# A change to a kernel

A Trainium2 kernel in Tile. Each change is traced through the code before it is run; then its result is given, and at the end why.

## The inputs

From the reference program:

~~~python
D_MODEL = 2048
BATCH = 1
SEQ = 512
DEPTH = 1
HEAD_DIM = 128
N_HEADS = D_MODEL // HEAD_DIM
N_HEADS_A = N_HEADS // 2
N_HEADS_B = N_HEADS - N_HEADS_A
WIDTH_A = N_HEADS_A * HEAD_DIM
WIDTH_B = N_HEADS_B * HEAD_DIM
DIL_CONFIGS = ((128, 1), (512, 4), (2048, 16))
DIL_BLOCK = 128
NSA_KV_GROUPS = 2
NSA_HPG = N_HEADS_B // NSA_KV_GROUPS
KV_WIDTH_B = NSA_KV_GROUPS * HEAD_DIM
CMP_BLOCK = 32
CMP_STRIDE = 16
CMP_HIDDEN = 2 * HEAD_DIM
SEL_BLOCK = 64
SEL_TOP_N = 16
SEL_FORCED_LOCAL = 2
SEL_Q_CHUNK = 64
FORCE_BONUS = 1.0e3
WIN_SIZE = 512
WIN_BLOCK = 128
N_GATES = 3
FFN_HIDDEN = -(-(8 * D_MODEL) // (3 * 256)) * 256
RMS_EPS = 1e-6
NEG_INF = -1e30
COL_SIZES = (WIDTH_A, WIDTH_A, WIDTH_A,
             WIDTH_B,
             KV_WIDTH_B, KV_WIDTH_B,
             KV_WIDTH_B, KV_WIDTH_B,
             KV_WIDTH_B, KV_WIDTH_B,
             N_HEADS_B * N_GATES)
P_IN = sum(COL_SIZES)
kernel_name = "hybrid_dilated_nsa_swiglu_block"
def setup_inputs(seed: int = 0) -> dict:
    key = jax.random.key(seed)
    ks = jax.random.split(key, 20)
    f32 = jnp.float32
    nrm = lambda k, shape, fan_in: jax.random.normal(k, shape, f32) * (fan_in ** -0.5)
    gain = lambda k, shape: 1.0 + 0.02 * jax.random.normal(k, shape, f32)
    return {
        "x": jax.random.normal(ks[0], (BATCH, SEQ, D_MODEL), f32),
        "norm1_g": gain(ks[1], (DEPTH, D_MODEL)),
        "w_in": nrm(ks[2], (DEPTH, D_MODEL, P_IN), D_MODEL),
        "cmp_pe_k": 0.1 * jax.random.normal(ks[3], (DEPTH, CMP_BLOCK, HEAD_DIM), f32),
        "cmp_w1_k": nrm(ks[4], (DEPTH, CMP_BLOCK * HEAD_DIM, CMP_HIDDEN), CMP_BLOCK * HEAD_DIM),
        "cmp_w2_k": nrm(ks[5], (DEPTH, CMP_HIDDEN, HEAD_DIM), CMP_HIDDEN),
        "cmp_pe_v": 0.1 * jax.random.normal(ks[6], (DEPTH, CMP_BLOCK, HEAD_DIM), f32),
        "cmp_w1_v": nrm(ks[7], (DEPTH, CMP_BLOCK * HEAD_DIM, CMP_HIDDEN), CMP_BLOCK * HEAD_DIM),
        "cmp_w2_v": nrm(ks[8], (DEPTH, CMP_HIDDEN, HEAD_DIM), CMP_HIDDEN),
        "grp_norm_a": gain(ks[9], (DEPTH, WIDTH_A)),
        "grp_norm_b": gain(ks[10], (DEPTH, WIDTH_B)),
        "w_out": nrm(ks[11], (DEPTH, WIDTH_A + WIDTH_B, D_MODEL), WIDTH_A + WIDTH_B),
        "norm2_g": gain(ks[12], (DEPTH, D_MODEL)),
        "w_gate": nrm(ks[13], (DEPTH, D_MODEL, FFN_HIDDEN), D_MODEL),
        "w_up": nrm(ks[14], (DEPTH, D_MODEL, FFN_HIDDEN), D_MODEL),
        "w_down": nrm(ks[15], (DEPTH, FFN_HIDDEN, D_MODEL), FFN_HIDDEN),
        "final_g": gain(ks[16], (D_MODEL,)),
    }
def setup_inputs(seed=0):
    import zlib
    import numpy as np
    out = dict(_drawn_inputs(seed))
    spreads = {}
    factors = {'norm1_g': 2.71,
     'cmp_pe_k': 8.0,
     'grp_norm_a': 15.389,
     'grp_norm_b': 15.802,
     'norm2_g': 5.2,
     'final_g': 8.433,
     'cmp_pe_v': 3.109}
    for name, (base, spread) in spreads.items():
        noise = np.random.default_rng([zlib.crc32(name.encode()), seed]).standard_normal(out[name].shape)
        drawn = base * np.exp(spread * noise) if base else spread * noise
        out[name] = __import__('jax').numpy.asarray(drawn.astype(out[name].dtype))
    for name, factor in factors.items():
        out[name] = (out[name] * factor).astype(out[name].dtype)
    return out
~~~

## The kernel

This version passes the check below. Parts that the changes do not touch are left out, as marked.

~~~python
import math
from collections import deque
from contextlib import ExitStack
import numpy as np
import concourse.bass as bass
import concourse.tile as tile
from concourse import mybir
from concourse._compat import with_exitstack
F32 = mybir.dt.float32
F32R = mybir.dt.float32r
AF = mybir.ActivationFunctionType
OP = mybir.AluOpType
S = 512
D = 2048
KB = D // 128
HD = 128
NH = 8
# ... lines 18 to 24 stand in the diff
TWO = 2
AHEAD = (1, 2)
CLOSE = (1, 2, 3, 4)
OFF_QA, OFF_KA, OFF_VA, OFF_QB = 0, 1024, 2048, 3072
OFF_KC, OFF_VC, OFF_KS, OFF_VS, OFF_KW, OFF_VW, OFF_G = 4096, 4352, 4608, 4864, 5120, 5376, 5632
SM_G1, SM_G2, SM_GF, SM_GA, SM_GB, SM_PK, SM_PV = 0, 16, 32, 48, 56, 64, 96
NSM = 128
NCMP = 31
MH, ML, WH, WL = 32, 32, 16, 16
W1_AFTER = {"ks": (0, 0), "kw": (0, 3), "vs": (4, 3), "vw": (3, 3)}
def plan():
    p = [("c", u) for u in range(8)]
    n = 0
    for name in ("ks", "kw", "vs", "vw"):
        for half in range(2):
            p.append(("in", name, 0, half))
            for _ in range(W1_AFTER[name][half]):
                p.append(("w1", n))
                n += 1
    for j in range(NH):
        if j == 4:
            for name in ("ks", "kw", "vs", "vw"):
                for half in range(2):
                    p.append(("in", name, 1, half))
        for name in ("qb", "qa", "ka", "va"):
            for half in range(2):
                p.append(("in", name, j, half))
# ... lines 52 to 57 stand in the diff
@with_exitstack
def block_kernel(ctx: ExitStack, tc: tile.TileContext, xt, wst, wdn, smalls, wg, w2c, bias, ident_in, out):
    nc = tc.nc
    ctx.enter_context(tc.manual_schedule())
    units = plan()
    pe, act, dve, pool_e, sp = nc.tensor, nc.scalar, nc.vector, nc.gpsimd, nc.sync
# ... lines 64 to 69 stand in the diff
    ident = base.tile([128, 128], F32, name="ident")
    ones = base.tile([128, 128], F32, name="ones")
    slot = {x: base.tile([128, KB * S + 64], F32R, name="a" + x) for x in "hl"}
    ah = slot["h"][:, MH:MH + KB * S].rearrange("p (a b) -> p a b", b=S)
    al = slot["l"][:, ML:ML + KB * S].rearrange("p (a b) -> p a b", b=S)
    dve.memset(ones, 1.0)
    act.activation(ident[:, :1], ones[:, :1], AF.Copy)
    warm = ps.tile([128, 512], F32, tag="misc", name="warm")
# ... lines 78 to 151 stand in the diff
        while i and lag[i - 1][0] > pos["half"] + n:
            i -= 1
        lag.insert(i, (pos["half"] + n, f))
    def flush():
        while lag:
            lag.popleft()[1]()
    def run_unit(subs):
        for k in range(0, len(subs), 4):
            h, l = next_half()
            for s in range(4):
                o, mh, ml, st, sp_ = subs[k + s]
                mm3(o, h[:, 128 * s:128 * s + 128], l[:, 128 * s:128 * s + 128], mh, ml, st, sp_)
                if s % 2:
                    side_hook[0]()
    class Rsqrt:
        def __init__(self, cols, width, eps=None):
            nt = len(cols)
            p = ps.tile([128, 512], F32, tag="misc", name="prs")
            for t, accs in enumerate(cols):
                for i, acc in enumerate(accs):
                    pe.matmul(p[:, 32 * t:32 * t + 32], acc, ones[:, :32], start=(i == 0), stop=(i == len(accs) - 1))
            rs = base.tile([128, 8, 8], F32, tag="rs", name="rs", bufs=2)
            self.rs = rs
            self.v, self.y, self.z = v, y, z = rs[:, 0, :nt], rs[:, 1, :nt], rs[:, 2, :nt]
            if eps is None:
                dve.tensor_scalar(v, p[:, :32 * nt:32], 1.0 / width, EPS, op0=OP.mult, op1=OP.add)
            else:
                dve.scalar_tensor_tensor(v, p[:, :32 * nt:32], 1.0 / width, eps, op0=OP.mult, op1=OP.add)
            act.activation(y, v, AF.Sqrt)
            dve.reciprocal(y, y)
            dve.scalar_tensor_tensor(z, y, -0.5, v, op0=OP.mult, op1=OP.mult)
            dve.tensor_tensor(z, z, y, op=OP.mult)
            dve.scalar_tensor_tensor(y, z, 1.5, y, op0=OP.add, op1=OP.mult)
        def invert(self):
            dve.tensor_tensor(self.z, self.v, self.y, op=OP.mult)
            dve.tensor_scalar(self.v, self.v, EPS, None, op0=OP.mult)
    class Spread:
        def __init__(self, col, on_act=False):
            self.n = col.shape[-1]
            self.r = base.tile([128, 512], F32, tag="r", name="r", bufs=2)
            for t in range(self.n):
                r = self.r[:, 128 * t:128 * t + 128]
                if on_act:
                    act.activation(r, ident, AF.Copy, scale=col[:, t:t + 1])
                else:
                    dve.tensor_scalar(r, ident, col[:, t:t + 1], None, op0=OP.mult)
        def __call__(self, copy=True, tag="misc", bufs=1):
            pb = ps.tile([128, 512], F32, tag=tag, name="prb", bufs=bufs)
            for t in range(self.n):
                c = slice(128 * t, 128 * t + 128)
                pe.matmul(pb[:, c], ones, self.r[:, c], start=True, stop=True)
            if not copy:
                return pb
            act.activation(self.r[:, :128 * self.n], pb[:, :128 * self.n], AF.Copy)
            return self.r
    def tokens(*accs):
        return [[a[:, 128 * t:128 * t + 128] for a in accs] for t in range(accs[0].shape[-1] // 128)]
# ... lines 209 to 305 left out
        p = ps.tile([128, 4, 128], F32, tag="misc", name="pgt")
# ... lines 307 to 312 left out
    def w1_unit(n):
# ... lines 314 to 318 left out
        for k in range(2):
            h, l = next_half()
            for a in range(2):
                q = 4 * i + 2 * k + a
                v, r = divmod(q, 16)
                wh, wl = h[:, 256 * a:256 * a + 256], l[:, 256 * a:256 * a + 256]
# ... lines 325 to 330 left out
        pt = ps.tile([128, 512], F32, tag="misc", name="phidt")
# ... lines 332 to 345 left out
        p2 = ps.tile([128, 512], F32, tag="misc", name="pcmp")
# ... lines 347 to 364 left out
    def evac(p, tag, scale=None, keep=False):
# ... lines 366 to 370 left out
        ph, pl = (MH, ML) if tag[0] == "k" else (WH, WL)
# ... lines 372 to 381 left out
        p = ps.tile([128, 512], F32, tag="misc", name="pv")
# ... lines 383 to 394 left out
    class Att:
        def __init__(self, kind, q, k, v, bias_t, gate, o, first, last, done=None):
            self.kind, self.q, self.k, self.v, self.bias = kind, q, k, v, bias_t
            self.gate, self.o, self.first, self.last, self.done = gate, o, first, last, done
            self.e = {}
            self.s_steps = [self.cmp_s] if kind == "cmp" else [lambda: self.s([3]), lambda: self.s([2]),
                                                               lambda: self.s([1, 0])]
            self.t_steps = [self.cmp_t, self.cmp_pv] if kind == "cmp" else [
                lambda: self.t([3]), lambda: self.t([2]), lambda: self.t([1, 0]), self.pv]
# ... lines 404 to 411 left out
        def s(self, tiles):
            p = ps.tile([128, 512], F32, tag="sc", name="psc", bufs=2)
            e = late["pool"].tile([128, 128 * sum(t + 1 for t in tiles)], F32, tag=f"e{tiles[0]}", name="e")
            st = late["pool"].tile([128, 4], F32, tag="st", name="st", bufs=4)
# ... lines 416 to 436 left out
        def t(self, tiles):
# ... lines 438 to 445 left out
            for t in tiles:
                src = p[:, 128 * o:128 * (o + t + 1)].rearrange("p (b q) -> p b q", q=128)
# ... lines 448 to 466 left out
        def cmp_s(self):
            p = ps.tile([128, 512], F32, tag="sc", name="psc", bufs=2)
            e = late["pool"].tile([128, 4, 32], F32, tag="ec", name="ec")
            e3 = late["e3"]
            st = late["pool"].tile([128, 16], F32, tag="stc", name="stc", bufs=2)
# ... lines 472 to 486 left out
        def cmp_t(self):
# ... lines 488 to 490 left out
            src = p.rearrange("p (b q) -> p b q", q=128)
# ... lines 492 to 502 left out
        for _ in range(2):
# ... lines 504 to 543 left out
    class V:
        def __init__(self, x=None):
            self.x = x
# ... lines 547 to 552 left out
        def f(p):
            act.activation(osb[:, i, :], p, AF.Copy)
            a = acc[:, grp, :]
            if first_acc[grp]:
                act.activation(a, p, AF.Square)
                first_acc[grp] = False
            else:
                t = tmp("osq")
                act.activation(t, p, AF.Square)
                pool_e.tensor_tensor(a, a, t, op=OP.add)
        return f
    def proj_block(upto=None):
        return ps.tile([128, 512], F32, tag="proj", name="pp", bufs=2)
    kv = {}
    n1 = 0
# ... lines 568 to 592 left out
    late["pool"] = attn.enter_context(tc.tile_pool(name="attn2", bufs=1))
# ... lines 594 to 599 left out
    for _ in range(2):
        queue.appendleft(lambda: next(comp[1], None))
    side_hook[0] = step
    for j in range(NH):
# ... lines 604 to 613 left out
        queue.append(Att("cmp", q, kc[:, 32 * g:32 * g + 32],
                         V(et_h[:96, 7 + 3 * g, :]), bb, 3 * j, o, True, False))
        queue.append(Att("sel", q, kv["ks"], kv["vs"], bb, 3 * j + 1, o, False, False))
        queue.append(Att("win", q, kv["kw"], kv["vw"], bb, 3 * j + 2, o, False, True, head_done(8 + j, 1)))
# ... lines 618 to 623 left out
            in_unit(p, half)
        k = evac(p, "ka")
        v = V()
        queue.append(Att("dil", q, k, v, ba, None, {}, True, True, head_done(j, 0)))
        p = proj_block()
        for half in range(2):
            in_unit(p, half)
            if j == NH - 1 and half == 0:
                cur["late"] = 1
                for i in range(8):
# ... lines 634 to 724 stand in the diff
        run_unit([(p, ah[:, c + k, :], al[:, c + k, :], k == 0, k == 7) for k in range(8)])
        return p
    rest = {}
    def close_attention():
        side_hook[0] = lambda: None
        def norms():
            r = rest["r"] = Rsqrt(tokens(acc[:, 0, :]) + tokens(acc[:, 1, :]), NH * HD)
            r.invert()
        def turn_a():
            rest["a"] = Spread(rest["r"].z[:, :4])
        def turn_q():
            r = rest["r"]
            rest["a"] = rest["a"](False, "o")
            dve.tensor_tensor(r.z[:, 4:], r.y[:, 4:], r.z[:, :4], op=OP.mult)
            rest["q"] = Spread(r.z[:, 4:])
        def close():
            rest["q"] = rest["q"]()
            attn.close()
            ffn = rest["ffn"] = ctx.enter_context(tc.tile_pool(name="ffn", bufs=1))
            for name in ("B11", "T1", "B21", "T4"):
                for x in "hl":
                    slot[name + x] = ffn.tile([128, 2048 + 64], F32R, name=name + x)
# ... lines 747 to 752 stand in the diff
                later(nb // 2, lambda nb=nb, p=p: add_b(nb, p))
        for i in range(8):
            later(i // 2, lambda i=i: split_act(8 + i, osb[:, i, :], sm[:, SM_GA + i:SM_GA + i + 1]))
        for n, f in zip(CLOSE, (norms, turn_a, turn_q, close)):
            later(n, f)
    def last_steps():
        step()
        if idle():
            close_attention()
    def add_b(nb, p):
        h = rest["hs"][:, nb, :]
        dve.tensor_tensor(h, h, rest["a"], op=OP.mult)
        dve.tensor_tensor(p, p, rest["q"], op=OP.mult)
        dve.tensor_tensor(h, h, p, op=OP.add)
    side_hook[0] = last_steps
    term = {}
    pab = []
    first = [ps.tile([128, 512], F32, tag="proj", name="pab", bufs=2) for _ in range(2)]
    run_unit([(first[n], ah[:, 4 * k + s, :], al[:, 4 * k + s, :], k == 0 and s == 0, k == 1 and s == 3)
              for k in range(2) for n in range(2) for s in range(4)])
    pab.extend(enumerate(first))
    for nb in range(2, KB):
        while "hs" not in rest and (nb == 4 and not idle() or nb == 2 and (queue or cur["s"])):
            step()
        p = out_unit(1, ("proj", "sc", "t")[nb // 2 % 3])
# ... lines 778 to 781 left out
    rab, hs, ffn = rest["r"], rest["hs"], rest["ffn"]
    for i, name in enumerate(("T3", "T2", "B22")):
        term[name] = tuple(a[:, 4 * i:4 * i + 4, :].rearrange("p a (b c) -> p (a b) c", c=256) for a in (ah, al))
    def ft(name="ft"):
        return ffn.tile([128, S], F32, tag="ft", name=name, bufs=2)
    sacc = ft("sacc")
    LO, HI = slice(0, 256), slice(256, 512)
    def gain2(nb):
        return sm[:, SM_G2 + nb:SM_G2 + nb + 1]
    def high(name, n, src, gain=1.0):
        act.activation(term[name][0][:, n, :], src, AF.Copy, scale=gain)
    def low(name, n, src, gain=None):
        h, l = (a[:, n, :] for a in term[name])
        if gain is None:
            dve.tensor_tensor(l, src, h.bitcast(F32), op=OP.subtract)
        else:
            dve.scalar_tensor_tensor(l, src, gain, h.bitcast(F32), op0=OP.mult, op1=OP.subtract)
    def terms(nb):
        h, k, n = hs[:, nb, :], hs[:, nb % 8, :], nb % 8
        g, gk = gain2(nb), gain2(nb % 8)
        sq = ps.tile([128, S], F32, tag="sc", name="sq", bufs=2)
        t = ps.tile([128, S], F32, tag="t", name="tm", bufs=2)
        def stt(o, a, b, op):
            dve.scalar_tensor_tensor(o, a, b, t[:, LO] if op != OP.bypass else t[:, HI], op0=OP.mult, op1=op)
        def sums():
            if nb:
                dve.tensor_tensor(sacc, sacc, sq, op=OP.add)
        def squares():
            act.activation(sq if nb else sacc, h, AF.Square)
        if nb < 8:
            def s1():
                dve.tensor_tensor(t[:, LO], h[:, LO], h[:, HI], op=OP.subtract)
                squares()
                high("B11", n, h[:, LO], g)
                high("T1", n, t[:, LO], g)
            def s2():
                sums()
                low("B11", n, h[:, LO], g)
                low("T1", n, t[:, LO], g)
            return [s1, s2]
        def s1():
            squares()
            act.activation(t[:, LO], k[:, HI], AF.Copy, scale=gk)
            high("B21", n, h[:, LO], g)
        def s2():
            dve.scalar_tensor_tensor(t[:, LO], h[:, HI], g, t[:, LO], op0=OP.mult, op1=OP.subtract)
            sums()
            low("B21", n, h[:, LO], g)
            high("T3", n, t[:, LO])
# ... lines 831 to 843 stand in the diff
        p = out_unit(0)
        later(0, lambda nb=nb, p=p: dve.tensor_tensor(hs[:, nb, :], hs[:, nb, :], p, op=OP.add))
        for i, f in enumerate(terms(nb)):
            later(i + 1, f)
    for n in range(8):
# ... lines 849 to 953 stand in the diff
        sqt = ft("sqt")
        eps = st["rs2"].v
        w = {}
        sq = deque()
        def scaled(r, nb, n, th):
            h = hs[:, nb:nb + n, (LO, HI)[th]]
            o = h
            if th:
                if nb % 4 == 0:
                    st["o"] = wp.tile([128, 1024], F32, tag="raw", name="scaled", bufs=LA)
                o = st["o"].rearrange("p (a b) -> p a b", b=256)[:, nb % 4:nb % 4 + n, :]
            dve.tensor_tensor(o, h, r[:, None, :256].to_broadcast([128, n, 256]), op=OP.mult)
            sp.dma_start(out[th, :, nb:nb + n, :], o)
        def square(nb, th):
            c = (LO, HI)[th]
            h = hs[:, nb, c]
            if nb == 0:
                act.activation(sacc[:, c], h, AF.Square)
            else:
                t = sqt[:, (LO, HI)[nb % 2]]
                act.activation(t, h, AF.Square)
                if nb < KB - 1:
                    (dve if nb > 12 else pool_e).tensor_tensor(sacc[:, c], sacc[:, c], t, op=OP.add)
            act.activation(h, h, AF.Copy, scale=sm[:, SM_GF + nb:SM_GF + nb + 1])
        r = None
        for th in range(2):
            c = (LO, HI)[th]
            for nb in range(KB):
                p = ps.tile([128, 512], F32, tag=("proj", "sc", "t")[nb % 3], name="pl", bufs=2)
                if not th:
                    w[nb] = next_half()
                wh, wl = w[nb]
# ... lines 986 to 1006 left out
        r = Spread(r.y)(False)
# ... lines 1008 to 1011 left out
def _constants():
    ident = np.eye(128, dtype=np.float32)
    slopes = 2.0 ** (-8.0 * np.arange(1, 17) / 16.0)
    p = np.arange(128)[:, None]
    r = p - (np.arange(512)[None, :] - 384)
    mult = ((r <= 128).astype(np.float64) + (r % 4 == 0) + (r % 16 == 0)) * (r >= 0)
    logm = np.where(mult > 0, np.log(np.maximum(mult, 1)), 0.0)
    t = 128 * np.arange(4)[None, :, None] + p[:, :, None]
    rc = t - (16 * np.arange(32)[None, None, :] + 31)
    bias = np.zeros((16, 128, 640), np.float32)
    for j in range(8):
        sa, sb = slopes[2 * j], slopes[2 * j + 1]
        bias[j, :, :512] = np.where(mult > 0, sa * r - logm, BIG)
        bias[8 + j, :, :512] = np.where(r >= 0, sb * r, BIG)
        bias[8 + j, :, 512:] = np.where(rc >= 0, sb * rc, BIG).reshape(128, 128)
    return ident, bias
def _layout(a):
    x = np.asarray(a["x"])[0]
    xt = np.ascontiguousarray(x.T).reshape(16, 128, 512)
    units = plan()
# ... lines 1032 to 1037 stand in the diff
    for i, u in enumerate(units):
        if u[0] == "c":
            b = w_in[256 * u[1]:256 * u[1] + 256, OFF_KC:OFF_KC + 512].reshape(2, 128, 512).transpose(1, 0, 2)
        elif u[0] == "w1":
            s, n = divmod(u[1], 8)
            b = w1[s][512 * n:512 * n + 512].reshape(4, 128, 256).transpose(1, 0, 2)
        elif u[0] == "in":
# ... lines 1045 to 1055 stand in the diff
        sm[:, off:off + n] = np.asarray(a[k]).reshape(n, 128).T
    for off, k in ((SM_PK, "cmp_pe_k"), (SM_PV, "cmp_pe_v")):
        sm[:, off:off + 32] = np.asarray(a[k])[0].T
    wg = np.ascontiguousarray(w_in[:, OFF_G:OFF_G + 24].reshape(16, 128, 24).transpose(1, 0, 2))
    w2 = np.stack([np.asarray(a[k])[0].reshape(2, 128, 128) for k in ("cmp_w2_k", "cmp_w2_v")])
    w2 = np.ascontiguousarray(w2.reshape(4, 128, 128).transpose(1, 0, 2))
    ident, bias = _constants()
    return {"xt": xt, "wst": wst, "wdn": wdn, "smalls": sm, "wg": wg, "w2c": w2, "bias": bias, "ident_in": ident}
_OUT = (2, 128, KB, 256)
def kernel(**inputs):
    import concourse.bacc as _bacc
# ... lines 1067 to 1071 left out
    for name, a in laid.items():
        arrays[f"in_{name}_dram"] = a
        args.append(nc.dram_tensor(f"in_{name}_dram", a.shape, mybir.dt.from_np(a.dtype),
                                   kind="ExternalInput").ap())
    args.append(nc.dram_tensor("out_0_dram", _OUT, F32, kind="ExternalOutput").ap())
# ... lines 1077 to 1079 left out
    y = r.results[0]["out_0_dram"].reshape(_OUT)
    y = y.transpose(0, 3, 2, 1)
    return np.ascontiguousarray(y.reshape(1, S, D))
~~~

## The check

Each version is built for the chip and then run in the instruction-level simulator with its race detector on. The run must end, and the outputs must be finite and agree with the reference within bounds. A version can fail by a data race, a semaphore race, a deadlock, NaN or inf, wrong values, a read of memory that it has not written, or a refusal by the build. The simulator fills memory that was never written with NaN and refuses most reads of bytes that still belong to an earlier tile. Tile gives a tile its slot at its first write; tiles of one tag take their slots in the order in which the code first writes them, while other ready work may be reordered; a deadlock over slots is found when the kernel is built. The race detector takes semaphore waits and drains, with what follows from them, as order. Queue order serves between TensorE's matmuls and transposes, except in the row-tile case below; on another engine it does not order a compute instruction's write after an earlier compute instruction's read, whatever the distance. It also counts as data races, when nothing orders them, two engines on one PSUM bank and 32-partition quadrant, reads included; two matmuls from different row tiles of one tiling mode into one bank and quadrant; and two Pool instructions in which different Q7 cores both read or both write the same 16 partitions, the cores being counted from each operand's start partition. A wait on an engine's compute instruction covers its earlier compute instructions. Most reads of SBUF or PSUM bytes last written under another tensor's name are refused, padding included.

## Change 1, to the kernel above

~~~diff
--- before.py
+++ after.py
@@ -18,7 +18,9 @@
 FF = 5632
 FB = FF // 128
 PH = 4
-NPH = FB // PH
+PAIRS = 20
+NCH = PAIRS // PH
+FC = 2 * PAIRS
 PASS2 = tuple(8 * b + a for a in range(8) for b in range(2))
 EPS = 1e-6
 BIG = 1e30
@@ -52,6 +54,7 @@
     for half in (1, 0):
         p += [("out", nb, half) for nb in (range(KB) if half else PASS2)]
     p += [("quad", f, q) for f in range(FB) for q in range(4)]
+    p += [("dq", c, m, q) for c in range(NCH) for m in range(4) for q in range(4)]
     return p
 IN_OFF = {"ks": OFF_KS, "kw": OFF_KW, "vs": OFF_VS, "vw": OFF_VW, "qb": OFF_QB, "qa": OFF_QA,
           "ka": OFF_KA, "va": OFF_VA}
@@ -64,6 +67,7 @@
     base = ctx.enter_context(tc.tile_pool(name="base", bufs=1))
     wp = ctx.enter_context(tc.tile_pool(name="wp", bufs=1))
     ps = ctx.enter_context(tc.tile_pool(name="ps", bufs=1, space=bass.MemoryType.PSUM))
+    scp = ctx.enter_context(tc.tile_pool(name="scp", bufs=1, space=bass.MemoryType.DRAM))
     def placed(pool, n, at, **kw):
         return pool.tile([128, n + 64], F32R, **kw)[:, at:at + n]
     sm = base.tile([128, NSM], F32, name="sm")
@@ -78,74 +82,111 @@
     for _ in range(12):
         pe.matmul(warm[:, :128], ones, ones, start=True, stop=True)
     raws = {}
-    state = {"dma": 0, "split": 0}
+    state = {"load": 0, "split": 0}
     LA = 4
+    free = {"raw": LA, "rawx": 0}
+    tag_of = {}
+    n_units = next(u for u, d in enumerate(units) if d[0] == "quad")
+    loads = [(u, wst[u], None) for u in range(n_units)]
+    for u in range(n_units, len(units), 4):
+        a11, a21, a22, a12 = (wst[u + q] for q in range(4))
+        loads += [((u, "A11"), a11, None), ((u, "Y"), a21, a22), ((u, "A12"), a12, None), ((u, "X"), a21, a11),
+                  ((u, "A22"), a22, None)]
+    loads += [(("fin", k), wdn[2 * k:2 * k + 2].rearrange("n p c -> p n c"), None) for k in range(KB // 2)]
+    pools = {"raw": wp}
     def load_to(n):
-        while state["dma"] < min(n, len(units)):
-            u = state["dma"]
-            t = wp.tile([128, 1024], F32, tag="raw", name="raw", bufs=LA)
-            for k in range(2 if u < TWO else 1):
-                c = slice(512 * k, 512 * k + 512) if u < TWO else slice(0, 1024)
-                sp.dma_start(t[:, c], wst[u][:, c])
-            raws[u] = t
-            state["dma"] += 1
-            if units[u] == ("quad", 0, 1):
-                pool_e.dma_start(t, wst[u + 1], accum_op=OP.add)
+        while state["load"] < min(n, len(loads)):
+            tag = max(free, key=lambda t: (free[t], t))
+            if not free[tag]:
+                return
+            free[tag] -= 1
+            key, src, more = loads[state["load"]]
+            t = pools[tag].tile([128, 1024], F32, tag=tag, name="raw", bufs=LA if tag == "raw" else 2)
+            if key in (0, 1):
+                for k in range(2):
+                    c = slice(512 * k, 512 * k + 512)
+                    sp.dma_start(t[:, c], src[:, c])
+            elif len(src.shape) == 3:
+                sp.dma_start(t.rearrange("p (n c) -> p n c", n=2), src)
+            else:
+                sp.dma_start(t, src)
+            if more is not None:
+                pool_e.dma_start(t, more, accum_op=OP.add)
+            raws[key] = t
+            tag_of[key] = tag
+            state["load"] += 1
+    def release(key):
+        del raws[key]
+        free[tag_of[key]] += 1
     late = {}
-    jobs = []
-    todo_b = deque()
     lag = deque()
-    def wsplit(even):
-        return (placed(wp, 512, MH if even else WH, tag="wh", name="wh", bufs=5),
-                placed(wp, 512, ML if even else WL, tag="wl", name="wl", bufs=5))
+    ring = {}
+    def wsplit(n, even):
+        if n not in ring:
+            ring.pop(n - 3, None)
+            ring[n] = wp.tile([128, 2048 + 64], F32R, tag="w", name="w", bufs=3)
+        at = MH if even else WH
+        return ring[n][:, at:at + 1024], ring[n][:, at + 1024:at + 2048]
     class Job:
-        def __init__(self, src, prep=None, post=None, load=None, dst=None, even=False):
-            self.src, self.prep, self.post, self.load, self.dst, self.even = src, prep, post, load, dst, even
+        def __init__(self, src, n=None, part=None, prep=None, load=None, dst=None, even=False, done=(), width=1024):
+            self.src, self.n, self.part, self.prep, self.load, self.dst = src, n, part, prep, load, dst
+            self.even, self.done, self.width = even, done, width
         def first(self):
             if self.load:
                 self.load()
-            if self.prep:
-                self.prep()
-            self.h, self.l = self.dst() if self.dst else wsplit(self.even)
+            if self.dst:
+                self.h, self.l = self.dst()
+            else:
+                self.h, self.l = wsplit(self.n, self.even)
+                if self.part is not None:
+                    c = slice(512 * self.part, 512 * self.part + 512)
+                    self.h, self.l = self.h[:, c], self.l[:, c]
             act.activation(self.h, self.src(), AF.Copy)
         def second(self):
             dve.tensor_tensor(self.l, self.src(), self.h.bitcast(F32), op=OP.subtract)
-            if self.post:
-                self.post()
+            for key in self.done:
+                release(key)
     def half_of(u, k):
         return lambda: raws[u][:, 512 * k:512 * k + 512]
-    for u, d in enumerate(units):
-        if d[0] != "quad":
-            for k in range(2):
-                jobs.append(Job(half_of(u, k), load=lambda u=u: load_to(u + 1), even=True))
+    jobs = []
+    for u, d in enumerate(units[:n_units]):
+        for k in range(2):
+            jobs.append(Job(half_of(u, k), load=lambda u=u: load_to(u + 1), even=True, done=(u,) if k else ()))
     n_plain = len(jobs)
     k = 2 * units.index(("out", 0, 1))
     jobs[k + 1], jobs[k + 2] = jobs[k + 2], jobs[k + 1]
-    total = n_plain + 14 * FB + KB * NPH
+    for i, j in enumerate(jobs):
+        j.n, j.part = i // 2, i % 2
     def split_to(n):
-        while state["split"] < min(n + 1, len(jobs)):
+        while state["split"] < min(n + 1, n_plain + 1):
             i = state["split"]
-            jobs[i].first()
+            if i < n_plain:
+                jobs[i].first()
             if i:
                 jobs[i - 1].second()
             state["split"] += 1
-            if state["split"] == total:
-                jobs[i].second()
+    wide = {}
+    turns = {}
     def mm3(o, wh, wl, mh, ml, start, stop):
         pe.matmul(o, wh, mh, start=start, stop=False)
         pe.matmul(o, wh, ml, start=False, stop=False)
         pe.matmul(o, wl, mh, start=False, stop=stop)
     pos = {"half": 0}
     side_hook = [lambda: None]
-    def next_half():
+    def tick():
         i = pos["half"]
         pos["half"] += 1
-        split_to(i + (AHEAD[i] if i < len(AHEAD) else 3 if i < len(jobs) - KB - 1 else 4))
         if i < n_plain:
-            load_to(i // 2 + LA)
+            split_to(i + (AHEAD[i] if i < len(AHEAD) else 3))
+        for f in turns.pop(i, ()):
+            f()
+        load_to(i // 2 + LA + (2 if i // 2 + LA + 2 > n_units else 0) if i < n_plain else len(loads))
         while lag and lag[0][0] <= i:
             lag.popleft()[1]()
-        j = jobs[i]
+        return i
+    def next_half():
+        i = tick()
+        j = jobs[i] if i < n_plain else wide[i]
         return j.h, j.l
     def later(n, f):
         i = len(lag)
@@ -634,91 +675,47 @@
                     later(i // 2, lambda i=i: split_act(i, osb[:, 8 + i, :], sm[:, SM_GB + i:SM_GB + i + 1]))
         t = evac_v(p)
         queue.append(lambda t=t, v=v: setattr(v, "x", v_turn(t, "va")))
-    base_u = units.index(("quad", 0, 0))
-    dn_loads = deque((p, nb) for p in range(NPH - 1) for nb in range(KB))
-    dn = {}
-    def load_dn():
-        if dn_loads:
-            k = dn_loads.popleft()
-            dn[k] = wp.tile([128, 512], F32, tag="rawd", name="rawd", bufs=2)
-            sp.dma_start(dn[k], wdn[k[0], k[1]])
-    fin = []
-    def load_fin(n):
-        while len(fin) < min(n, KB // 2):
-            k = 2 * len(fin)
-            fin.append(wp.tile([128, 1024], F32, tag="raw", name="fin", bufs=LA))
-            sp.dma_start(fin[-1].rearrange("p (n c) -> p n c", n=2), wdn[NPH - 1, k:k + 2].rearrange("n p c -> p n c"))
-    def quad_jobs(f, order):
-        u = base_u + 4 * f
-        def q(i, k):
-            return raws[u + i][:, 512 * k:512 * k + 512]
-        def comb(o, x):
-            return lambda: dve.tensor_tensor(o(), o(), x(), op=OP.add)
-        def fetch(o, i, k):
-            return lambda: pool_e.dma_start(o(), wst[u + i][:, 512 * k:512 * k + 512], accum_op=OP.add)
-        def nxt(i):
-            return lambda: load_to(u + 4 + i + 1)
-        r = {}
-        for k in range(2):
-            A11, A21, A22, A12 = (lambda i=i, k=k: q(i, k) for i in range(4))
-            if f == 0:
-                r["P1", k] = Job(A11, load=None if k else nxt(-1), post=fetch(A11, 1, k))
-                r["P5", k] = Job(A21, post=fetch(A21, 0, k))
-                r["P7", k] = Job(A11)
-                r["P2", k] = Job(A12)
-                r["P4", k] = Job(A22, prep=comb(A12, A21))
-                r["P6", k] = Job(A21)
-                r["P3", k] = Job(A12)
-            else:
-                r["P1", k] = Job(A11)
-                r["P7", k] = Job(A11, prep=comb(A11, A21))
-                r["P4", k] = Job(A22, post=comb(A21, A22))
-                r["P5", k] = Job(A21)
-                r["P6", k] = Job(A22, prep=comb(A22, A11))
-                r["P2", k] = Job(A12)
-                r["P3", k] = Job(A12, prep=comb(A12, A22))
-        if f + 1 < FB:
-            if f == 0:
-                r["P6", 1].post = nxt(2)
-                r["P3", 1].post = nxt(3)
-            else:
-                r["P6", 1].post = nxt(0)
-                r["P5", 1].post = nxt(1)
-                r["P3", 1].post = nxt(3)
-        else:
-            r["P6", 1].post = lambda: load_fin(1)
-            r["P5", 1].post = lambda: load_fin(2)
-            r["P3", 1].post = lambda: load_fin(LA)
-        r["P1", 0].even = f in (1, 2) or f % 8 == 5
-        return [r[p, k] for p in order for k in range(2)]
     ORDER0 = ("P1", "P5", "P2", "P7", "P4", "P6", "P3")
-    ORDER = ("P1", "P7", "P4", "P6", "P5", "P2", "P3")
-    def dn_job(p, nb):
-        return Job(lambda: dn[p, nb], post=load_dn)
+    ORDER = ("P1", "P5", "P6", "P2", "P7", "P3", "P4")
+    def at(i, f):
+        turns.setdefault(i, []).append(f)
+    def quad_jobs(u, order, even):
+        def raw(k):
+            return lambda: raws[u, k]
+        def comb(k):
+            def f():
+                dve.tensor_tensor(raws[u, "Y"], raws[u, "Y"], raws[u, k], op=OP.add)
+                release((u, k))
+            return f
+        r = {"P1": Job(raw("A11"), even=even), "P5": Job(raw("Y")), "P6": Job(raw("Y"), prep=comb("A11")),
+             "P2": Job(raw("A12")), "P7": Job(raw("X"), done=((u, "X"),)),
+             "P3": Job(raw("Y"), prep=comb("A12"), done=((u, "Y"),)), "P4": Job(raw("A22"), done=((u, "A22"),))}
+        return [r[p] for p in order]
     def kept(nb):
         def f():
-            t, n = ("", nb) if nb < 8 else ("B11" if nb < 12 else "T1", nb % 4)
-            return tuple(slot[t + x][:, at + 512 * n:at + 512 * n + 512] for x, at in (("h", WH), ("l", WL)))
+            t, n = ("B11", "T1", "B21", "T4", "")[nb // 2 % 5], nb % 2 + (2 if nb > 9 else 0)
+            return tuple(slot[t + x][:, WH + 512 * n:WH + 512 * n + 512] for x in "hl")
         return f
-    sched = []
-    for f in range(FB):
-        qj = quad_jobs(f, ORDER if f else ORDER0)
-        p = f // PH - 1
-        nb = 0
-        for i, name in enumerate(ORDER if f else ORDER0):
-            sched.append(("q", f, name))
-            jobs += qj[2 * i:2 * i + 2]
-            if f and f % PH == 0 and i > 1:
-                for _ in range(4):
-                    if nb < KB:
-                        sched.append(("d", p, nb))
-                        jobs.append(dn_job(p, nb))
-                        nb += 1
+    sched = [("g", f, 0) for f in range(FB)] + [("d", c, m) for c in range(NCH) for m in range(4)]
+    now_at = n_plain
+    for i, (kind, f, m) in enumerate(sched):
+        for job in quad_jobs(n_units + 4 * i, ORDER if i else ORDER0, i in (1, 2) or i % 8 == 5):
+            job.n = now_at // 2
+            wide[now_at] = job
+            at(now_at - 4, job.first)
+            at(now_at - 3, job.second)
+            if job.prep:
+                at(now_at - 5, job.prep)
+            now_at += 2
+    for i in turns:
+        if i % 2:
+            turns[i].sort(key=lambda f: f.__name__ != "second")
     for nb in range(KB):
-        jobs.append(Job(lambda nb=nb: fin[nb // 2][:, 512 * (nb % 2):512 * (nb % 2) + 512], dst=kept(nb),
-                        post=(lambda nb=nb: load_fin(nb // 2 + LA + 1)) if nb % 2 else None))
-    load_dn()
-    load_dn()
+        job = wide[now_at] = Job(lambda nb=nb: raws["fin", nb // 2][:, 512 * (nb % 2):512 * (nb % 2) + 512],
+                                 dst=kept(nb), done=(("fin", nb // 2),) if nb % 2 else ())
+        at(now_at - 4, job.first)
+        at(now_at - 3, job.second)
+        now_at += 1
     def out_unit(half, tag="proj"):
         p = ps.tile([128, 512], F32, tag=tag, name="pab", bufs=2)
         c = 8 - 8 * half
@@ -747,6 +744,8 @@
                 term[name] = tuple(slot[name + x][:, at:at + 2048].rearrange("p (a b) -> p a b", b=256)
                                    for x, at in (("h", MH), ("l", ML)))
             rest["hs"] = ffn.tile([128, KB, S], F32, name="hs")
+            pools["rawx"] = ffn
+            free["rawx"] = 2
             for nb in range(KB):
                 sp.dma_start(rest["hs"][:, nb, :], xt[nb])
             for nb, p in pab:
@@ -831,13 +830,13 @@
         def s3():
             dve.scalar_tensor_tensor(t[:, HI], k[:, LO], gk, t[:, LO], op0=OP.mult, op1=OP.add)
             low("T3", n, t[:, LO])
-            high("T2", n, t[:, HI])
+            high("T2", n, t[:, HI], -1.0)
         def s4():
             dve.scalar_tensor_tensor(t[:, LO], h[:, LO], g, t[:, HI], op0=OP.mult, op1=OP.subtract)
-            low("T2", n, t[:, HI])
-            high("T4", n, t[:, LO])
+            low("T2", n, t[:, HI], -1.0)
+            high("T4", n, t[:, LO], -1.0)
         def s5():
-            low("T4", n, t[:, LO])
+            low("T4", n, t[:, LO], -1.0)
         return [s1, s2, s3, s4, s5]
     for i in range(KB):
         nb = PASS2[i]
@@ -849,105 +848,179 @@
         later(4 + n, lambda n=n: high("B22", n, hs[:, 8 + n, HI], gain2(8 + n)))
         later(5 + n, lambda n=n: low("B22", n, hs[:, 8 + n, HI], gain2(8 + n)))
     OPERAND = {"P1": "B11", "P2": "B21", "P3": "B22", "P4": "T4", "P5": "T1", "P6": "T2", "P7": "T3"}
-    banks = {n: ps.tile([128, 512], F32, tag=t, name=n, bufs=2)
-             for n, t in (("P1", "proj"), ("P7", "proj"), ("P4", "sc"), ("P6", "sc"), ("P3", "t"))}
-    banks["P5"] = ps.tile([128, 512], F32, tag="o", name="P5")
-    dbanks = {}
+    BANK = {"P1": "E", "P6": "E", "P7": "E", "P4": "E", "P5": "F", "P3": "F", "P2": "G"}
+    TAG = {"E": "proj", "F": "sc", "G": "t"}
+    BANK0 = {"P1": ("a", "proj"), "P2": ("a", "proj"), "P7": ("P7", "proj"), "P5": ("P5", "o"), "P4": ("P4", "sc"),
+             "P6": ("P6", "sc"), "P3": ("P3", "t")}
     st = {}
-    def product(f, name):
-        key = {"P2": "P1", "P3": "P5" if f else "P3"}.get(name, name)
-        if key == name:
-            st[key] = banks[name]
-        p = st[key][:, :256]
-        th, tl = term[OPERAND[name]]
-        for k in range(2):
-            h, l = next_half()
-            for s in range(4):
-                mm(p, h[:, 128 * s:128 * s + 128], l[:, 128 * s:128 * s + 128], th[:, 4 * k + s, :],
-                   tl[:, 4 * k + s, :], key == name and k == 0 and s == 0, k == 1 and s == 3)
     def mm(o, wh, wl, mh, ml, start, stop):
         pe.matmul(o, wh, mh, start=start, stop=False, skip_group_check=True)
         pe.matmul(o, wh, ml, start=False, stop=False, skip_group_check=True)
         pe.matmul(o, wl, mh, start=False, stop=stop, skip_group_check=True)
-    def finish(f, g, u, c):
-        g, u = g[:, c], u[:, c]
-        h, l = ah[:, 12 + f % PH, c], al[:, 12 + f % PH, c]
-        act.activation(g, g, AF.Silu)
-        def up():
-            dve.tensor_tensor(u, u, g, op=OP.mult)
-            act.activation(h, u, AF.Copy, scale=-1.0)
-        n = 0 if c == LO else 1
-        later(n, up)
-        later(n + 1, lambda: dve.scalar_tensor_tensor(l, u, -1.0, h.bitcast(F32), op0=OP.mult, op1=OP.subtract))
-    def after(f, name):
+    def product(kind, f, m, name):
+        if kind == "g" and not f:
+            key, tag = BANK0[name]
+        else:
+            key = BANK[name]
+            tag = TAG[key]
+        new = name in ("P1", "P5", "P2") or (key == name)
+        if new and not (name == "P2" and key == "a"):
+            st[key] = ps.tile([128, 512], F32, tag=tag, name=key, bufs=1 if tag == "o" else 2)
+        else:
+            new = False
+        p = st[key]
+        th, tl = term[OPERAND[name]]
+        for k in range(2):
+            i = tick()
+            job = wide[i - k]
+            for s in range(4):
+                c = slice(512 * k + 128 * s, 512 * k + 128 * s + 128)
+                n = 4 * k + s if kind == "g" else 4 * ((f + 1) % 2) + s
+                o = p[:, 256 * k:256 * k + 256] if kind == "d" else p[:, :256]
+                mm(o, job.h[:, c], job.l[:, c], th[:, n, :], tl[:, n, :], new and k == 0 and s == 0, k == 1 and s == 3)
+    def add(o, a, b):
+        dve.tensor_tensor(o, a, b, op=OP.add)
+    def sub(o, a, b):
+        dve.tensor_tensor(o, a, b, op=OP.subtract)
+    stage = [a[:, 12:16, :].rearrange("p a b -> p (a b)") for a in (ah, al)]
+    scr = [scp.tile([128, 14 * 1024], F32, name=f"scr{c}") for c in range(NCH)]
+    def st_high(k, n, src):
+        act.activation(stage[0][:, 256 * k:256 * k + 256 * n], src, AF.Copy)
+    def st_low(k, n, src):
+        c = slice(256 * k, 256 * k + 256 * n)
+        dve.tensor_tensor(stage[1][:, c], src, stage[0][:, c].bitcast(F32), op=OP.subtract)
+    def stt(o, a, b):
+        dve.scalar_tensor_tensor(o, a, -1.0, b, op0=OP.mult, op1=OP.subtract)
+    def store(i):
+        for x in range(2):
+            d = scr[i // PH].rearrange("p (x n s c) -> p x n s c", x=2, n=7, s=PH)[:, x, :, i % PH, :]
+            sp.dma_start(d, stage[x][:, :1792].bitcast(F32).rearrange("p (n c) -> p n c", c=256))
+    NAMES = ("B11", "T1", "B21", "B22", "T2", "T3", "T4")
+    def fetch(c, name, x):
+        k = 7 * x + NAMES.index(name)
+        n = 4 * ((c + 1) % 2)
+        sp.dma_start(term[name][x][:, n:n + 4, :].bitcast(F32), scr[c][:, 1024 * k:1024 * k + 1024].rearrange("p (a b) -> p a b", b=256))
+    def pair_terms(f, u):
+        def even1():
+            st["v"] = ps.tile([128, 512], F32, tag="o", name="v")
+            act.activation(st["v"][:, HI], u[:, HI], AF.Copy)
+        def even2():
+            sub(u[:, HI], u[:, LO], u[:, HI])
+            st_high(0, 2, u)
+        def even3():
+            act.activation(st["v"][:, LO], u[:, HI], AF.Copy)
+            st_low(0, 2, u)
+        def odd1():
+            st_high(2, 2, u)
+            v = st["v"]
+            sub(v[:, HI], u[:, HI], v[:, HI])
+            stt(v[:, LO], v[:, LO], u[:, HI])
+        def odd2():
+            st_low(2, 2, u)
+            v = st["v"]
+            st_high(4, 2, v)
+            stt(u[:, LO], v[:, LO], u[:, LO])
+        def odd3():
+            st_high(6, 1, u[:, LO])
+            st_low(4, 2, st["v"])
+            st_low(6, 1, u[:, LO])
+        for i, g in enumerate((odd1, odd2, odd3) if f % 2 else (even1, even2, even3)):
+            later(i, g)
+        if f % 2:
+            later(5, lambda: store(f // 2))
+    def hidden(f, u):
+        h, l = ah[:, 12 + f % PH, :], al[:, 12 + f % PH, :]
+        later(0, lambda: act.activation(h, u, AF.Copy, scale=-1.0))
+        later(1, lambda: dve.scalar_tensor_tensor(l, u, -1.0, h.bitcast(F32), op0=OP.mult, op1=OP.subtract))
+    def gate(f, name):
+        p = {k: st[k] for k in "EFG" if k in st}
         def x(k):
-            return st[k][:, :256]
-        def add(o, a, b):
-            dve.tensor_tensor(o, a, b, op=OP.add)
-        def sub(o, a, b):
-            dve.tensor_tensor(o, a, b, op=OP.subtract)
-        g, u = st.get("g"), st.get("u")
-        if name == "P1":
+            return p[k][:, :256]
+        def g1():
             st["g"] = ft()
-            st["u"] = ft() if f else None
-            act.activation(st["g"][:, LO], x("P1"), AF.Copy)
-        elif name == "P6":
-            sub(g[:, HI], g[:, LO], x("P6"))
-            if not f:
-                dve.tensor_tensor(g[:, LO], x("P1"), st["r2"][:, LO], op=OP.mult)
+            act.activation(st["g"][:, LO], x("E"), AF.Copy)
+        def g5():
+            st["u"] = ft()
+            act.activation(st["u"][:, HI], x("F"), AF.Copy)
+        def g6():
+            act.activation(st["g"][:, HI], x("E"), AF.Copy)
+        def g2():
+            add(st["g"][:, LO], st["g"][:, LO], x("G"))
+        def g7():
+            add(st["u"][:, HI], st["u"][:, HI], x("E"))
+        def g3():
+            g = st["g"]
+            add(g[:, HI], g[:, HI], x("F"))
+            dve.tensor_tensor(g, g, st["r2"], op=OP.mult)
+            act.activation(g, g, AF.Silu)
+            later(0, lambda: dve.tensor_tensor(st["u"][:, HI], st["u"][:, HI], g[:, HI], op=OP.mult))
+        def g4():
+            dve.tensor_tensor(st["u"][:, LO], x("E"), st["g"][:, LO], op=OP.mult)
+        later(0, {"P1": g1, "P5": g5, "P6": g6, "P2": g2, "P7": g7, "P3": g3, "P4": g4}[name])
+        if name == "P4":
+            later(0, lambda: after_gate(f))
+    def after_gate(f):
+        (pair_terms if f < FC else hidden)(f, st["u"])
+    def gate0(name):
+        p = dict(st)
+        def x(k):
+            return p[k][:, :256]
+        def g1():
+            st["g"] = ft()
+            act.activation(st["g"][:, LO], x("a"), AF.Copy)
+        def g6():
+            g, u = st["g"], st["u"]
+            add(g[:, HI], g[:, LO], x("P6"))
+            dve.tensor_tensor(g[:, LO], x("a"), st["r2"][:, LO], op=OP.mult)
             add(u[:, LO], g[:, HI], x("P7"))
-            if not f:
-                add(u[:, HI], u[:, LO], x("P5"))
-                sub(u[:, LO], u[:, LO], x("P4"))
-                add(g[:, HI], g[:, HI], x("P5"))
-        elif name == "P5":
             add(u[:, HI], u[:, LO], x("P5"))
-            sub(u[:, LO], u[:, LO], x("P4"))
-        elif name == "P2":
-            dve.tensor_tensor(g[:, LO], x("P1"), st["r2"][:, LO], op=OP.mult)
-            if f == FB - 1:
-                finish(f, g, u, LO)
-        elif name == "P3":
-            add(g[:, HI], g[:, HI], x("P5" if f else "P3"))
+            add(u[:, LO], u[:, LO], x("P4"))
+            add(g[:, HI], g[:, HI], x("P5"))
+        def g3():
+            g, u = st["g"], st["u"]
+            add(g[:, HI], g[:, HI], x("P3"))
             dve.tensor_tensor(g[:, HI], g[:, HI], st["r2"][:, HI], op=OP.mult)
-            finish(f, g, u, HI if f == FB - 1 else slice(0, 512))
-    def down(ph, nb):
-        n = nb % (3 if ph else 2)
-        if n not in dbanks:
-            dbanks[n] = banks["P3"] if not n else (ps.tile([128, 512], F32, tag="t", name="pd", bufs=2) if n == 1 else
-                                                ps.tile([128, 512], F32, tag="misc", name="pd"))
-        p = dbanks[n]
-        h, l = next_half()
-        for c in (LO, HI):
-            for i in range(PH):
-                mm(p[:, c], h[:, 128 * i:128 * i + 128], l[:, 128 * i:128 * i + 128], ah[:, 12 + i, c],
-                   al[:, 12 + i, c], i == 0, i == PH - 1)
-        def add():
-            if not ph:
-                dve.tensor_tensor(hs[:, nb, :], hs[:, nb, :], st["inv"], op=OP.mult)
-            dve.tensor_tensor(hs[:, nb, :], hs[:, nb, :], p, op=OP.add)
-        later(1, add)
-    for kind, a, b in sched:
-        if kind == "d":
-            down(a, b)
-            continue
-        f, name = a, b
-        product(f, name)
-        if f == 0:
-            if name == "P7":
-                r = st["rs2"] = Rsqrt(tokens(sacc), D, rab.v[:, :4])
-                r.invert()
-                dve.tensor_tensor(r.z, r.z, rab.y[:, :4], op=OP.mult)
-                later(1, lambda r=r: st.update(inv=Spread(r.z, True), r2=Spread(r.y)))
-            if name == "P6":
-                st["inv"] = st["inv"](False)
-                act.activation(st["rs2"].rs[:, 7, :1], ones[:, :1], AF.Silu)
-                st["r2"] = st["r2"](tag="t", bufs=2)
-                st["u"] = ft()
-            if name in ("P1", "P6", "P3"):
-                later(0 if name == "P1" else 1, lambda name=name: after(0, name))
-        elif name in ("P1", "P6", "P5", "P2", "P3"):
-            later({(FB - 1, "P2"): 0, (FB - 1, "P3"): 3}.get((f, name), 1), lambda f=f, name=name: after(f, name))
+            act.activation(g, g, AF.Silu)
+            later(0, lambda: (dve.tensor_tensor(u, u, g, op=OP.mult), after_gate(0)))
+        if name in ("P1", "P6", "P3"):
+            later(1 if name == "P6" else 0, {"P1": g1, "P6": g6, "P3": g3}[name])
+    def down(m, name):
+        p = {k: st[k].rearrange("p (a b) -> p a b", b=256) for k in "EFG" if k in st}
+        n1, n2 = slice(2 * m, 2 * m + 2), slice(8 + 2 * m, 10 + 2 * m)
+        n, c, op = {"P1": (n1, LO, sub), "P5": (n2, HI, add), "P6": (n1, HI, sub), "P2": (n1, LO, sub),
+                    "P7": (n2, HI, add), "P3": (n1, HI, sub), "P4": (n2, LO, add)}[name]
+        h = hs[:, n, c]
+        later(0, lambda: op(h, h, p[BANK[name]]))
+    def scale_in(nb):
+        dve.tensor_tensor(hs[:, nb, :], hs[:, nb, :], st["inv"], op=OP.mult)
+    for kind, f, m in sched:
+        order = ORDER if kind == "d" or f else ORDER0
+        for i, name in enumerate(order):
+            product(kind, f, m, name)
+            if kind == "d":
+                down(m, name)
+                k = 7 * m + i
+                if k % 2 and f + 1 < NCH:
+                    later(1, lambda c=f + 1, k=k: fetch(c, OPERAND[ORDER[k // 4]], k // 2 % 2))
+            elif f:
+                gate(f, name)
+                if f <= KB and name == "P2":
+                    later(1, lambda nb=f - 1: scale_in(nb))
+                if f == FB - 1:
+                    for x in range(2):
+                        later(x, lambda name=name, x=x: fetch(0, OPERAND[name], x))
+            else:
+                if name == "P7":
+                    r = st["rs2"] = Rsqrt(tokens(sacc), D, rab.v[:, :4])
+                    r.invert()
+                    dve.tensor_tensor(r.z, r.z, rab.y[:, :4], op=OP.mult)
+                    later(1, lambda r=r: st.update(inv=Spread(r.z, True), r2=Spread(r.y)))
+                if name == "P6":
+                    st["inv"] = st["inv"](False)
+                    act.activation(st["rs2"].rs[:, 7, :1], ones[:, :1], AF.Silu)
+                    st["r2"] = st["r2"](tag="t", bufs=2)
+                    st["u"] = ft()
+                gate0(name)
     def last():
         todo = deque()
         sacc = ft("sacc")
@@ -1032,6 +1105,7 @@
     w_in, w_out = np.asarray(a["w_in"])[0], np.asarray(a["w_out"])[0]
     w_gate, w_up, w_down = (np.asarray(a[k])[0] for k in ("w_gate", "w_up", "w_down"))
     w1 = [np.asarray(a[k])[0] for k in ("cmp_w1_k", "cmp_w1_v")]
+    wd = w_down.reshape(FB, 128, KB, 128)
     wst = np.empty((len(units), 128, 1024), np.float32)
     def cols(w, c, half):
         return w[1024 * half:1024 * half + 1024, c:c + 128].reshape(8, 128, 128).transpose(1, 0, 2)
@@ -1045,11 +1119,14 @@
             b = cols(w_in, IN_OFF[u[1]] + 128 * u[2], u[3])
         elif u[0] == "out":
             b = cols(w_out, 128 * u[1], u[2])
+        elif u[0] == "dq":
+            _, c, m, q = u
+            nb = 2 * m + (8 if q in (1, 2) else 0)
+            b = wd[8 * c + (q > 1):8 * c + 8:2, :, nb:nb + 2].transpose(1, 2, 0, 3)
         else:
             b = cols((w_gate, w_up)[u[2] in (1, 2)], 128 * u[1], u[2] > 1)
         wst[i] = b.reshape(128, 1024)
-    wdn = np.ascontiguousarray(w_down.reshape(NPH, PH, 128, KB, 128).transpose(0, 3, 2, 1, 4))
-    wdn = wdn.reshape(NPH, KB, 128, 512)
+    wdn = np.ascontiguousarray(wd[FC:].transpose(2, 1, 0, 3)).reshape(KB, 128, 512)
     sm = np.zeros((128, NSM), np.float32)
     for off, k, n in ((SM_G1, "norm1_g", 16), (SM_G2, "norm2_g", 16), (SM_GF, "final_g", 16),
                       (SM_GA, "grp_norm_a", 8), (SM_GB, "grp_norm_b", 8)):
~~~

### Trace

1. The hunks in order.
- Constants: `PAIRS=20`, `NCH=5`, `FC=40`.
- `plan()` gains 80 "dq" units.
- A DRAM pool `scp` is added.
- Loader: list `loads`, tags "raw" (4) and "rawx" (2), counters `free`/`release`. Tag "w" (3 × 2112 floats) replaces "wh"/"wl"; `turns`/`wide`/`tick` replace the later part of `jobs`.
- `quad_jobs`, `kept` and `sched` are rewritten.
- `close` opens "rawx" in `ffn`.
- T2 and T4 change sign.
- Products accumulate in banks E, F, G (proj, sc, t); `v` uses tag "o". `stage`, `scr`, `store` and `fetch` are new, and `down` becomes a Winograd product.
- Host layout: `wd`, "dq", smaller `wdn`.

2. Raw slots in the plain part: can `raws[u]` be missing? At tick 2a, from a = 1 on, `split_to` runs seconds through job 2a+2, so units ≤ a are released, while loads reach a+4. That leaves 3 outstanding of 4. At the swapped pair (U = first "out"), tick 2U-1 has U, U+1, U+2 outstanding, again 3. At tick n_plain-4 the limit is n_units+4 and outstanding are one unit plus A11, Y, A12, X, which makes 5 of 6. `rawx` joined in `close`, before `out_unit(0)`. A11 was loaded by tick n_plain-5, so `first` at n_plain-4 finds it.

3. Wide jobs, slots relative to P1 = 0: P5 2, P6 4, P2 6, P7 8, P3 10, P4 12. `comb("A11")` is at -1 and P5's `second`, which reads the old Y, is also at -1. Which comes first? The sort on odd ticks puts "second" first, and `now_at` is even, so both ticks are odd. `comb("A12")` is at 5; P6's second is at 1 and P2's at 3. For ORDER0, P6's second and P3's prep meet at 7, and the sort orders them as well. Releases are A11 -1, A12 and X 5, Y 7, A22 9. The next product set needs A11 at 10, and by 7 five slots are free. Every slot's readers are issued before its next writer, so no cycle appears.

4. Ring "w": job n is first written at 2n-4 (wide) or 2n-3 (plain), and ring n-3 was last multiplied at 2n-5. The third slot is free by issue order, including across the n_plain seam.

5. Gate algebra. With A' = (A11, A12, -A21, -A22), Y = A21+A22 = -S1 and the T1 operand is B11-B12 = -T1, so P5 is right. Y+A11 = -S2 meets the newly negated T2, so P6 has its plain sign. A22 meets T4 = T2-B21 and gives -P4. X = A11+A21 = S3. E then runs P1, P1+P6 (U2), U3, U3-P4. `g` LO = P1+P2, HI = U2+P5+P3; `u` HI = P5+U3, LO = the last E. These are C11, C12, C22, C21. `gate0` adds P6 and P4 in agreement with the new signs.

6. Are mid-accumulation reads timely? `g1` runs at tick 2 and P6 writes E at 4; `g6` runs at 6 and P7 writes at 8; `g7` runs at 10 and P4 writes at 12. The matmuls are later in code, so Tile adds the waits, also per bank. Each E, F, G tile begins with `start` through `new`; later members have it false. In the "d" form, k=1 writes columns 256:512 without `start`. The Trainium skill's PSUM page says a first matmul clears the whole bank's bits and a later one overwrites where they are clear, so no stale sum remains.

7. PSUM slots. Could `r2` hold a "t" slot for ever? `Spread.__call__` has `copy=True`, so `st["r2"]` is the SBUF tile. `inv` holds "misc" until `scale_in(15)`, at f=16; no other misc tile is printed in that range. `v` follows P5 in "o", and P5's last read, `g6`, precedes it. At f=1 the proj and sc tiles have been read by `g6`.

8. "ft" slots, with P1 at T for pair f: `g4` and `after_gate` run at T+14, pair terms at T+15..17, the new `g` at T+16, the new `u` at T+18. For pair 0 the terms are at ticks 2, 3, 4 of f=1, and the new `u` is at 4 with `even3` queued earlier under the same key. Equal keys keep insertion order, so the old `u` is fully read.

9. Pair terms: even gives B11 = u11, T1 = u11-u12; `v` HI = u12, LO = u11-u12. Odd: HI = u22-u12 (T3), LO = -(u11-u12)-u22 = -T2, and `u` LO = T2-u21 = T4. These match step 5. Since u = -hidden, rows n1 need subtraction and n2 addition; the table in `down` has exactly that. Each DVE instruction has at most one PSUM tensor (`sub(v, u, v)`, `stt(u, v, u)`), which is legal, and both halves of `v` are written before `st_high(4, 2, v)`.

10. Scratch: pair i writes `[x, n, i%4]` of `scr[i//4]`, i = 0, 10, 19 giving chunks 0, 2, 4. `store` reads 1792 columns, all written by highs 0..6 and lows 0..6. `fetch` takes 1024 columns at 1024·(7x+n), i.e. four pairs. Weight s is `wd[8c+(q>1)+2s]`, so f = 2(4c+s)+parity agrees. Chunk 0 lands in blocks 4..7 and is read there; chunk 1 uses 0..3, chunk 4 uses 4..7. In the "d" loop odd k from 1 to 27 yields 14 fetches, each operand twice. The same queue would not order a DMA after a store; Tile tracks the pool tile `scr`, and the DMA's writes to `term` against the matmuls, so completion waits are generated. Both sides are bitcast to F32, so no HWDGE cast arises.

11. `stage` is `ah[:, 12:16]`; T3, T2, B22 take 0..11, so they are disjoint. `hidden` for f=40..43 writes 12..15 after the last store, a tracked hazard. `kept`: nb 0..7 writes columns 16..1040 of the four slots, while chunk 4 reads from 32+1024 = 1056. nb 8 writes slot "a" at tick N+4 and nb 10 writes column 1040 up at N+6, where N ends the products. All reads of those bytes are earlier.

12. Down shapes: `p` viewed [128,2,256] against `hs[:, n, c]` [128,2,256]. `wdn` becomes [16,128,512] from blocks 40..43, matching four hidden blocks. `last` takes fin jobs through `next_half`; N = n_plain+14·64 agrees. Part of `last` is left out.

13. Space in the ffn phase, per partition, from printed tiles. Base: sm, ident, ones 1536, slots 66048, rs 512, r 4096, together 72192. wp: 43520 before, 16384+25344 = 41728 now. ffn: 67584+32768+4096 = 104448 before, +8192 = 112640 now. Totals are 220160 before, 226560 now. The active size is 229376, leaving 2816. The passing total already exceeds 212992, so the 208 KiB figure on the SBUF page is not the limit in force here. Other base tiles may be in left-out lines; the printed ones fit.

14. Weighing: no printed line produces a fault. The riskiest access is the scratch round trip, closed by Tile's tracking of `scr` and the index match in step 10. Remaining doubts are the tight space and the F32 DMA into operands of F32R matmuls. The forecast is a pass.

Verdict before the run: it passes the check (chance of passing: 75 in 100).

### Result

The version passed the check. It also gave the right result on a Trainium2 chip.

## Why change 1 passed

A near version deadlocked:

~~~text
DeadlockException: Deadlock detected!
Tile ft_7492 (needed by I-7493, InstActivation from kernel.py::945) is waiting for a slot of tag 'ft' (without tag= or offset=, a tile's tag is its name) of pool 'ffn' (bufs=2); all of that tag's slots are held by ft_7386, ft_7461.
Tile raw_7545 (needed by I-7546, InstDMACopy from kernel.py::112) is waiting for a slot of tag 'raw' (without tag= or offset=, a tile's tag is its name) of pool 'wp' (bufs=4); all of that tag's slots are held by raw_7190, raw_7316, raw_7405, raw_7510.
If the tiles on a line above must be live at the same time, raise bufs= for their tag or give some of them another tag.
  line 1156, in kernel: with tile.TileContext(nc) as tc:
~~~

From that version to this one (the hunks that bear on the fault; 2 others are left out):

~~~diff
--- before.py
+++ after.py
@@ -903,35 +902,35 @@
         sp.dma_start(term[name][x][:, n:n + 4, :].bitcast(F32), scr[c][:, 1024 * k:1024 * k + 1024].rearrange("p (a b) -> p a b", b=256))
     def pair_terms(f, u):
-        tm = {}
         def even1():
-            act.activation(stash["h"], u[:, HI], AF.Copy)
-            act.activation(stash["l"], u[:, LO], AF.Copy)
+            st["v"] = ps.tile([128, 512], F32, tag="o", name="v")
+            act.activation(st["v"][:, HI], u[:, HI], AF.Copy)
         def even2():
             sub(u[:, HI], u[:, LO], u[:, HI])
             st_high(0, 2, u)
         def even3():
+            act.activation(st["v"][:, LO], u[:, HI], AF.Copy)
             st_low(0, 2, u)
         def odd1():
             st_high(2, 2, u)
-            t = tm["t"] = ps.tile([128, 512], F32, tag="o", name="tm")
-            sub(t[:, LO], u[:, HI], stash["h"])
-            stt(t[:, HI], t[:, LO], stash["l"])
+            v = st["v"]
+            sub(v[:, HI], u[:, HI], v[:, HI])
+            stt(v[:, LO], v[:, LO], u[:, HI])
         def odd2():
             st_low(2, 2, u)
-            t = tm["t"]
-            st_high(4, 2, t)
-            stt(u[:, LO], t[:, HI], u[:, LO])
+            v = st["v"]
+            st_high(4, 2, v)
+            stt(u[:, LO], v[:, LO], u[:, LO])
         def odd3():
             st_high(6, 1, u[:, LO])
-            st_low(4, 2, tm["t"])
+            st_low(4, 2, st["v"])
             st_low(6, 1, u[:, LO])
         for i, g in enumerate((odd1, odd2, odd3) if f % 2 else (even1, even2, even3)):
-            later(1 + i, g)
+            later(i, g)
         if f % 2:
-            later(6, lambda: store(f // 2))
+            later(5, lambda: store(f // 2))
     def hidden(f, u):
         h, l = ah[:, 12 + f % PH, :], al[:, 12 + f % PH, :]
-        later(1, lambda: act.activation(h, u, AF.Copy, scale=-1.0))
-        later(2, lambda: dve.scalar_tensor_tensor(l, u, -1.0, h.bitcast(F32), op0=OP.mult, op1=OP.subtract))
+        later(0, lambda: act.activation(h, u, AF.Copy, scale=-1.0))
+        later(1, lambda: dve.scalar_tensor_tensor(l, u, -1.0, h.bitcast(F32), op0=OP.mult, op1=OP.subtract))
     def gate(f, name):
         p = {k: st[k] for k in "EFG" if k in st}
@@ -983,8 +982,7 @@
             dve.tensor_tensor(g[:, HI], g[:, HI], st["r2"][:, HI], op=OP.mult)
             act.activation(g, g, AF.Silu)
-            later(0, lambda: dve.tensor_tensor(u, u, g, op=OP.mult))
-            later(0, lambda: after_gate(0))
+            later(0, lambda: (dve.tensor_tensor(u, u, g, op=OP.mult), after_gate(0)))
         if name in ("P1", "P6", "P3"):
-            later(0 if name == "P1" else 1, {"P1": g1, "P6": g6, "P3": g3}[name])
+            later(1 if name == "P6" else 0, {"P1": g1, "P6": g6, "P3": g3}[name])
     def down(m, name):
         p = {k: st[k].rearrange("p (a b) -> p a b", b=256) for k in "EFG" if k in st}
~~~

The tightest place is the hand-over from pair 0 to gate block 1 on tag `ft`, which has `bufs=2`. Count ticks from P1 of f=1, so P3 of f=0 ends just before tick 0.

In the passing version `g3` is queued with delay 0 and runs at tick 0. The product with `g` and `after_gate(0)` run at tick 1, so `even1`, `even2`, `even3` get keys 2, 3, 4. `g5`, which makes the new `u`, also gets key 4 but is queued later, and `while i and lag[i - 1][0] > pos["half"] + n` keeps equal keys in insertion order. The old `u` is therefore finished with first.

In the near version `g3` had delay 1 and the terms used `later(1 + i, g)`: `after_gate(0)` ran at tick 2 and the terms fell on 4, 5, 6. `g5`, at 4, then came before `even2` and `even3`, which still use the old `u`.

That fits the message: an InstActivation waits for an `ft` slot, both held, likely by the old `u` and the new `g`. The `raw` line is likely a consequence. By the same count either delay cut alone leaves `even3` at 5, after `g5`; with this version's `even3`, whose activation then waits behind `g5` on ACT, both are needed (not run). The deciding rule is that a tile takes its slot at its first write and that, under `tc.manual_schedule()`, an instruction that waits for a slot holds up everything written after it on its engine, so a slot that only a later instruction on the same engine frees is a deadlock.

The trace in hindsight. Step 8 decided it: "the new `u` is at 4 with `even3` queued earlier under the same key" is the order whose loss deadlocked the near version. The sums of step 13 recount to 220160 and 226560 bytes, leaving 2816. That space doubt, which rested on base tiles in left-out lines and on inferring the limit from the earlier total, is settled by the pass, as is the F32 DMA into F32R operands. The end of step 12 rested on left-out lines of `last`.

To carry over. When delayed closures share a two-slot tag, compute the key of each last use and of the next first write, separately for the first block, whose product order and delays differ. Where keys tie, check that the queue keeps insertion order.
